# Placement of the second operand transpose inside the first unit of the retention and pooling output projections on the tensor engine

A Trainium2 kernel in raw Bass, reviewed for correctness before it was run.

## The reference

~~~python
import math
import jax, jax.numpy as jnp
from jax import lax
import numpy as np
D_MODEL = 2048
BATCH = 1
SEQ = 256
DEPTH = 2
N_MIXERS = 2
N_RET_LAYERS = (DEPTH + 1) // 2
N_POOL_LAYERS = DEPTH // 2
EPS = 1e-6
N_RET_HEADS = 8
RET_QK_DIM = D_MODEL
RET_V_DIM = 2 * D_MODEL
RET_HEAD_QK = RET_QK_DIM // N_RET_HEADS
RET_HEAD_V = RET_V_DIM // N_RET_HEADS
RET_GATE_DIM = RET_V_DIM
RET_IN_COLS = 2 * RET_QK_DIM + RET_V_DIM + RET_GATE_DIM
RET_CHUNK = 128
ROPE_BASE = 10000.0
POOL_WIDTH = 2 * D_MODEL
POOL_WINDOWS = (2, 4, 8, 16)
POOL_GROUPS = len(POOL_WINDOWS)
POOL_GROUP_DIM = POOL_WIDTH // POOL_GROUPS
def rms_norm(x, g):
    xf = x.astype(jnp.float32)
    y = xf * lax.rsqrt(jnp.mean(xf * xf, axis=-1, keepdims=True) + EPS)
    return (y * g.astype(jnp.float32)).astype(x.dtype)
def rope(x, seq_len):
    d = x.shape[-1]
    half = d // 2
    inv = ROPE_BASE ** (-jnp.arange(half, dtype=jnp.float32) / half)
    ang = jnp.arange(seq_len, dtype=jnp.float32)[:, None] * inv[None, :]
    cos = jnp.cos(ang)[None, :, None, :]
    sin = jnp.sin(ang)[None, :, None, :]
    x1, x2 = x[..., :half], x[..., half:]
    return jnp.concatenate([x1 * cos - x2 * sin, x1 * sin + x2 * cos], axis=-1)
def retention_log_decay():
    h = jnp.arange(N_RET_HEADS, dtype=jnp.float32)
    return jnp.log1p(-jnp.exp2(-5.0 - h))
def chunkwise_retention(q, k, v):
    B, S, H, dk = q.shape
    dv = v.shape[-1]
    C = RET_CHUNK
    NC = S // C
    lg = retention_log_decay()
    idx = jnp.arange(C, dtype=jnp.float32)
    diff = idx[:, None] - idx[None, :]
    mask = jnp.where(diff[None] >= 0,
                     jnp.exp(jnp.maximum(diff, 0.0)[None] * lg[:, None, None]), 0.0)
    q_decay = jnp.exp((idx[None, :] + 1.0) * lg[:, None])
    k_decay = jnp.exp((C - 1.0 - idx[None, :]) * lg[:, None])
    chunk_decay = jnp.exp(C * lg)
    def to_chunks(t):
        return t.reshape(B, NC, C, H, t.shape[-1]).transpose(1, 0, 3, 2, 4)
    qc, kc, vc = to_chunks(q), to_chunks(k), to_chunks(v)
    def body(state, inp):
        qi, ki, vi = inp
        scores = jnp.einsum('bhid,bhjd->bhij', qi, ki) * mask[None]
        inner = jnp.einsum('bhij,bhje->bhie', scores, vi)
        cross = jnp.einsum('bhid,bhde->bhie', qi * q_decay[None, :, :, None], state)
        new_state = (chunk_decay[None, :, None, None] * state
                     + jnp.einsum('bhjd,bhje->bhde', ki * k_decay[None, :, :, None], vi))
        return new_state, inner + cross
    state0 = jnp.zeros((B, H, dk, dv), jnp.float32)
    _, out = lax.scan(body, state0, (qc, kc, vc))
    return out.transpose(1, 0, 3, 2, 4).reshape(B, S, H, dv)
def retention_layer(x, g_norm, w_in, gn, w_out):
    B, S, _ = x.shape
    h = rms_norm(x, g_norm)
    p = h @ w_in
    q, k, v, z = jnp.split(p, [RET_QK_DIM, 2 * RET_QK_DIM, 2 * RET_QK_DIM + RET_V_DIM], axis=-1)
    q = rope(q.astype(jnp.float32).reshape(B, S, N_RET_HEADS, RET_HEAD_QK), S)
    k = rope(k.astype(jnp.float32).reshape(B, S, N_RET_HEADS, RET_HEAD_QK), S) * (RET_HEAD_QK ** -0.5)
    v = v.astype(jnp.float32).reshape(B, S, N_RET_HEADS, RET_HEAD_V)
    o = chunkwise_retention(q, k, v)
    mu = jnp.mean(o, axis=-1, keepdims=True)
    var = jnp.mean(jnp.square(o - mu), axis=-1, keepdims=True)
    o = ((o - mu) * lax.rsqrt(var + EPS)).reshape(B, S, RET_V_DIM) * gn.astype(jnp.float32)
    o = o.astype(x.dtype) * jax.nn.silu(z)
    return o @ w_out
def pooling_layer(x, g_norm, w_in, w_grp, b_grp, scale, w_out):
    B, S, _ = x.shape
    h = rms_norm(x, g_norm)
    p = h @ w_in
    u, z = jnp.split(p, [POOL_WIDTH], axis=-1)
    u = u.reshape(B, S, POOL_GROUPS, POOL_GROUP_DIM)
    uf = u.astype(jnp.float32)
    cs = jnp.concatenate([jnp.zeros((B, 1, POOL_GROUPS, POOL_GROUP_DIM), jnp.float32),
                          jnp.cumsum(uf, axis=1)], axis=1)
    t = jnp.arange(S)
    pooled = []
    for gi, w in enumerate(POOL_WINDOWS):
        lo = jnp.maximum(t + 1 - w, 0)
        cnt = jnp.minimum(t + 1, w).astype(jnp.float32)[None, :, None]
        win_sum = cs[:, 1:, gi] - jnp.take(cs[:, :, gi], lo, axis=1)
        pooled.append(win_sum / cnt)
    pooled = jnp.stack(pooled, axis=2)
    mix = (pooled - uf).astype(x.dtype)
    mix = jnp.einsum('bsgc,gcd->bsgd', mix, w_grp) + b_grp
    mix = mix.reshape(B, S, POOL_WIDTH) * scale
    return (mix * jax.nn.silu(z)) @ w_out
def first_inputs(seed: int = 0) -> dict:
    key = jax.random.key(seed)
    ks = jax.random.split(key, 13)
    f32 = jnp.float32
    nr, npl = N_RET_LAYERS, N_POOL_LAYERS
    return {
        "x": jax.random.normal(ks[0], (BATCH, SEQ, D_MODEL), f32),
        "ret_norm": 1.0 + 0.05 * jax.random.normal(ks[1], (nr, D_MODEL), f32),
        "ret_w_in": jax.random.normal(ks[2], (nr, D_MODEL, RET_IN_COLS), f32) * D_MODEL ** -0.5,
        "ret_gn": 1.0 + 0.05 * jax.random.normal(ks[3], (nr, RET_V_DIM), f32),
        "ret_w_out": jax.random.normal(ks[4], (nr, RET_V_DIM, D_MODEL), f32) * RET_V_DIM ** -0.5,
        "pool_norm": 1.0 + 0.05 * jax.random.normal(ks[5], (npl, D_MODEL), f32),
        "pool_w_in": jax.random.normal(ks[6], (npl, D_MODEL, 2 * POOL_WIDTH), f32) * D_MODEL ** -0.5,
        "pool_w_grp": jax.random.normal(ks[7], (npl, POOL_GROUPS, POOL_GROUP_DIM, POOL_GROUP_DIM), f32) * POOL_GROUP_DIM ** -0.5,
        "pool_b_grp": 0.01 * jax.random.normal(ks[8], (npl, POOL_GROUPS, POOL_GROUP_DIM), f32),
        "pool_scale": 1.0 + 0.1 * jax.random.normal(ks[9], (npl, POOL_WIDTH), f32),
        "pool_w_out": jax.random.normal(ks[10], (npl, POOL_WIDTH, D_MODEL), f32) * POOL_WIDTH ** -0.5,
        "final_norm": 1.0 + 0.05 * jax.random.normal(ks[11], (D_MODEL,), f32),
    }
def first_block(x, ret_norm, ret_w_in, ret_gn, ret_w_out, pool_norm, pool_w_in,
              pool_w_grp, pool_b_grp, pool_scale, pool_w_out, final_norm):
    h = x
    for i in range(DEPTH):
        j = i // N_MIXERS
        if i % N_MIXERS == 0:
            h = h + retention_layer(h, ret_norm[j], ret_w_in[j], ret_gn[j], ret_w_out[j])
        else:
            h = h + pooling_layer(h, pool_norm[j], pool_w_in[j], pool_w_grp[j],
                                  pool_b_grp[j], pool_scale[j], pool_w_out[j])
    return rms_norm(h, final_norm)
DEPTH_2 = 1
Q_BLOCK = 128
ROPE_THETA = 10000.0
NORM_EPS = 1e-6
MLA_HEADS = 8
MLA_NOPE_DIM = 128
MLA_ROPE_DIM = 64
MLA_V_DIM = 128
MLA_Q_LORA = 512
MLA_KV_LORA = 256
MLA_OUT = MLA_HEADS * MLA_V_DIM
DIFF_HEADS = 4
DIFF_HEAD_DIM = 128
DIFF_V_DIM = 2 * DIFF_HEAD_DIM
DIFF_W = DIFF_HEADS * 2 * DIFF_HEAD_DIM
DIFF_OUT = DIFF_HEADS * DIFF_V_DIM
MIX_WIDTH = MLA_OUT + DIFF_OUT
IN_SPLITS = (MLA_Q_LORA, MLA_KV_LORA, MLA_ROPE_DIM, DIFF_W, DIFF_W, DIFF_W)
IN_WIDTH = sum(IN_SPLITS)
MEM_TOKENS = 256
X_HEADS = 4
X_HEAD_DIM = 128
X_WIDTH = X_HEADS * X_HEAD_DIM
FFN_HIDDEN = int(math.ceil(8 * D_MODEL / 3 / 256) * 256)
def rms_norm_2(x, g, eps=NORM_EPS):
    xf = x.astype(jnp.float32)
    y = xf * lax.rsqrt(jnp.mean(xf * xf, axis=-1, keepdims=True) + eps)
    return (y * g.astype(jnp.float32)).astype(x.dtype)
def rope_tables(positions, dim):
    inv_freq = ROPE_THETA ** (-jnp.arange(0, dim, 2, dtype=jnp.float32) / dim)
    ang = positions.astype(jnp.float32)[..., None] * inv_freq
    return jnp.cos(ang), jnp.sin(ang)
def apply_rope(t, cos, sin):
    shp = cos.shape[:2] + (1,) * (t.ndim - 3) + cos.shape[-1:]
    c, s = cos.reshape(shp), sin.reshape(shp)
    half = t.shape[-1] // 2
    t1 = t[..., :half].astype(jnp.float32)
    t2 = t[..., half:].astype(jnp.float32)
    return jnp.concatenate([t1 * c - t2 * s, t1 * s + t2 * c], axis=-1).astype(t.dtype)
def _to_blocks(t):
    b, s = t.shape[:2]
    return jnp.moveaxis(t.reshape((b, s // Q_BLOCK, Q_BLOCK) + t.shape[2:]), 1, 0)
def _from_blocks(t):
    t = jnp.moveaxis(t, 0, 1)
    return t.reshape((t.shape[0], t.shape[1] * t.shape[2]) + t.shape[3:])
def mla_attention(q_nope, q_rope, k_nope, k_rope, v):
    scale = (MLA_NOPE_DIM + MLA_ROPE_DIM) ** -0.5
    def block(qs):
        qn_b, qr_b = qs
        s = (jnp.einsum('bqhd,bkhd->bhqk', qn_b, k_nope)
             + jnp.einsum('bqhr,bkr->bhqk', qr_b, k_rope))
        p = jax.nn.softmax(s.astype(jnp.float32) * scale, axis=-1).astype(v.dtype)
        return jnp.einsum('bhqk,bkhd->bqhd', p, v)
    return _from_blocks(lax.map(block, (_to_blocks(q_nope), _to_blocks(q_rope))))
def diff_attention(q1, q2, k1, k2, v, lam):
    scale = DIFF_HEAD_DIM ** -0.5
    def block(qs):
        q1_b, q2_b = qs
        p1 = jax.nn.softmax(jnp.einsum('bqhd,bkhd->bhqk', q1_b, k1).astype(jnp.float32) * scale, axis=-1)
        p2 = jax.nn.softmax(jnp.einsum('bqhd,bkhd->bhqk', q2_b, k2).astype(jnp.float32) * scale, axis=-1)
        p = (p1 - lam * p2).astype(v.dtype)
        return jnp.einsum('bhqk,bkhe->bqhe', p, v)
    return _from_blocks(lax.map(block, (_to_blocks(q1), _to_blocks(q2))))
def second_inputs(seed: int = 0) -> dict:
    key = jax.random.key(seed)
    ks = iter(jax.random.split(key, 40))
    def dense(shape):
        return jax.random.normal(next(ks), shape, jnp.float32) * (shape[-2] ** -0.5)
    def gain(n):
        return 1.0 + 0.02 * jax.random.normal(next(ks), (DEPTH_2, n), jnp.float32)
    x = jax.random.normal(next(ks), (BATCH, SEQ, D_MODEL), jnp.float32)
    mem = jax.random.normal(next(ks), (BATCH, MEM_TOKENS, D_MODEL), jnp.float32)
    offsets = jax.random.randint(next(ks), (BATCH, 1), 0, 1024, dtype=jnp.int32)
    positions = jnp.arange(SEQ, dtype=jnp.int32)[None, :] + offsets
    return {
        "x": x,
        "mem": mem,
        "positions": positions,
        "g_mix": gain(D_MODEL),
        "w_in": dense((DEPTH_2, D_MODEL, IN_WIDTH)),
        "g_q_lat": gain(MLA_Q_LORA),
        "w_uq": dense((DEPTH_2, MLA_Q_LORA, MLA_HEADS * (MLA_NOPE_DIM + MLA_ROPE_DIM))),
        "g_kv_lat": gain(MLA_KV_LORA),
        "w_ukv": dense((DEPTH_2, MLA_KV_LORA, MLA_HEADS * (MLA_NOPE_DIM + MLA_V_DIM))),
        "lambda_q1": 0.1 * jax.random.normal(next(ks), (DEPTH_2, DIFF_HEAD_DIM), jnp.float32),
        "lambda_k1": 0.1 * jax.random.normal(next(ks), (DEPTH_2, DIFF_HEAD_DIM), jnp.float32),
        "lambda_q2": 0.1 * jax.random.normal(next(ks), (DEPTH_2, DIFF_HEAD_DIM), jnp.float32),
        "lambda_k2": 0.1 * jax.random.normal(next(ks), (DEPTH_2, DIFF_HEAD_DIM), jnp.float32),
        "g_diff_sub": gain(DIFF_V_DIM),
        "w_out": dense((DEPTH_2, MIX_WIDTH, D_MODEL)),
        "g_xattn": gain(D_MODEL),
        "g_mem": gain(D_MODEL),
        "w_xq": dense((DEPTH_2, D_MODEL, X_WIDTH)),
        "w_xk": dense((DEPTH_2, D_MODEL, X_WIDTH)),
        "w_xv": dense((DEPTH_2, D_MODEL, X_WIDTH)),
        "w_xo": dense((DEPTH_2, X_WIDTH, D_MODEL)),
        "g_ffn": gain(D_MODEL),
        "w_gate": dense((DEPTH_2, D_MODEL, FFN_HIDDEN)),
        "w_up": dense((DEPTH_2, D_MODEL, FFN_HIDDEN)),
        "w_down": dense((DEPTH_2, FFN_HIDDEN, D_MODEL)),
        "g_final": 1.0 + 0.02 * jax.random.normal(next(ks), (D_MODEL,), jnp.float32),
    }
def second_block(x, mem, positions, g_mix, w_in, g_q_lat, w_uq, g_kv_lat, w_ukv,
              lambda_q1, lambda_k1, lambda_q2, lambda_k2, g_diff_sub, w_out,
              g_xattn, g_mem, w_xq, w_xk, w_xv, w_xo,
              g_ffn, w_gate, w_up, w_down, g_final):
    b, s, _ = x.shape
    m_len = mem.shape[1]
    cos_r, sin_r = rope_tables(positions, MLA_ROPE_DIM)
    cos_d, sin_d = rope_tables(positions, DIFF_HEAD_DIM)
    split_pts = [int(v) for v in np.cumsum(IN_SPLITS)[:-1]]
    for layer in range(DEPTH_2):
        h = rms_norm_2(x, g_mix[layer])
        proj = h @ w_in[layer]
        c_q, c_kv, k_rope, dq, dk, dv = jnp.split(proj, split_pts, axis=-1)
        q = (rms_norm_2(c_q, g_q_lat[layer]) @ w_uq[layer]).reshape(b, s, MLA_HEADS, MLA_NOPE_DIM + MLA_ROPE_DIM)
        q_nope = q[..., :MLA_NOPE_DIM]
        q_rope = apply_rope(q[..., MLA_NOPE_DIM:], cos_r, sin_r)
        kv = (rms_norm_2(c_kv, g_kv_lat[layer]) @ w_ukv[layer]).reshape(b, s, MLA_HEADS, MLA_NOPE_DIM + MLA_V_DIM)
        k_nope, v_mla = kv[..., :MLA_NOPE_DIM], kv[..., MLA_NOPE_DIM:]
        k_rope = apply_rope(k_rope, cos_r, sin_r)
        out_mla = mla_attention(q_nope, q_rope, k_nope, k_rope, v_mla).reshape(b, s, MLA_OUT)
        dq = apply_rope(dq.reshape(b, s, DIFF_HEADS, 2, DIFF_HEAD_DIM), cos_d, sin_d)
        dk = apply_rope(dk.reshape(b, s, DIFF_HEADS, 2, DIFF_HEAD_DIM), cos_d, sin_d)
        dv = dv.reshape(b, s, DIFF_HEADS, DIFF_V_DIM)
        lambda_init = 0.8 - 0.6 * math.exp(-0.3 * layer)
        lam = (jnp.exp(jnp.sum(lambda_q1[layer].astype(jnp.float32) * lambda_k1[layer].astype(jnp.float32)))
               - jnp.exp(jnp.sum(lambda_q2[layer].astype(jnp.float32) * lambda_k2[layer].astype(jnp.float32)))
               + lambda_init)
        o_diff = diff_attention(dq[..., 0, :], dq[..., 1, :], dk[..., 0, :], dk[..., 1, :], dv, lam)
        o_diff = rms_norm_2(o_diff, g_diff_sub[layer], eps=1e-5) * (1.0 - lambda_init)
        out_diff = o_diff.reshape(b, s, DIFF_OUT)
        x = x + jnp.concatenate([out_mla, out_diff], axis=-1) @ w_out[layer]
        hx = rms_norm_2(x, g_xattn[layer])
        hm = rms_norm_2(mem, g_mem[layer])
        xq = (hx @ w_xq[layer]).reshape(b, s, X_HEADS, X_HEAD_DIM)
        xk = (hm @ w_xk[layer]).reshape(b, m_len, X_HEADS, X_HEAD_DIM)
        xv = (hm @ w_xv[layer]).reshape(b, m_len, X_HEADS, X_HEAD_DIM)
        sc = jnp.einsum('bqhd,bkhd->bhqk', xq, xk).astype(jnp.float32) * (X_HEAD_DIM ** -0.5)
        p = jax.nn.softmax(sc, axis=-1).astype(xv.dtype)
        xo = jnp.einsum('bhqk,bkhd->bqhd', p, xv).reshape(b, s, X_WIDTH)
        x = x + xo @ w_xo[layer]
        hf = rms_norm_2(x, g_ffn[layer])
        x = x + (jax.nn.silu(hf @ w_gate[layer]) * (hf @ w_up[layer])) @ w_down[layer]
    return rms_norm_2(x, g_final)
def setup_inputs(seed=0):
    out = dict(first_inputs(seed))
    for name, value in second_inputs(seed + 1).items():
        if name != "x":
            out[name + "_2"] = value
    return out
def reference(
    x, ret_norm, ret_w_in, ret_gn, ret_w_out, pool_norm, pool_w_in, pool_w_grp, pool_b_grp,
    pool_scale, pool_w_out, final_norm, mem_2, positions_2, g_mix_2, w_in_2, g_q_lat_2, w_uq_2,
    g_kv_lat_2, w_ukv_2, lambda_q1_2, lambda_k1_2, lambda_q2_2, lambda_k2_2, g_diff_sub_2,
    w_out_2, g_xattn_2, g_mem_2, w_xq_2, w_xk_2, w_xv_2, w_xo_2, g_ffn_2, w_gate_2, w_up_2,
    w_down_2, g_final_2,
):
    x = first_block(
        x, ret_norm, ret_w_in, ret_gn, ret_w_out, pool_norm, pool_w_in, pool_w_grp, pool_b_grp,
        pool_scale, pool_w_out, final_norm,
    )
    return second_block(
        x, mem_2, positions_2, g_mix_2, w_in_2, g_q_lat_2, w_uq_2, g_kv_lat_2, w_ukv_2,
        lambda_q1_2, lambda_k1_2, lambda_q2_2, lambda_k2_2, g_diff_sub_2, w_out_2, g_xattn_2,
        g_mem_2, w_xq_2, w_xk_2, w_xv_2, w_xo_2, g_ffn_2, w_gate_2, w_up_2, w_down_2, g_final_2,
    )
_drawn_inputs = setup_inputs
def setup_inputs(seed=0):
    import zlib
    import numpy as np
    out = dict(_drawn_inputs(seed))
    spreads = {}
    factors = {'pool_b_grp': 5.028,
     'g_mix_2': 3.021,
     'g_q_lat_2': 8.0,
     'g_kv_lat_2': 8.0,
     'lambda_k1_2': 8.0,
     'g_diff_sub_2': 4.928,
     'g_xattn_2': 8.0,
     'g_mem_2': 8.0,
     'g_ffn_2': 4.295,
     'g_final_2': 2.738}
    for name, (base, spread) in spreads.items():
        noise = np.random.default_rng([zlib.crc32(name.encode()), seed]).standard_normal(out[name].shape)
        drawn = base * np.exp(spread * noise) if base else spread * noise
        out[name] = __import__('jax').numpy.asarray(drawn.astype(out[name].dtype))
    for name, factor in factors.items():
        out[name] = (out[name] * factor).astype(out[name].dtype)
    return out
~~~

## The kernel before

This version passed the check below.

Parts that the change does not touch are left out, as marked.

~~~python
import math
from contextlib import ExitStack
import concourse.bass as bass
from concourse import mybir
import numpy as np
F32 = mybir.dt.float32
F32R = mybir.dt.float32r
I32 = mybir.dt.int32
ACT = mybir.ActivationFunctionType
ALU = mybir.AluOpType
AXX = mybir.AxisListType.X
P = 128
SEQ = 256
TT = SEQ // P
D = 2048
KT = D // P
NB = 512
UK = 4
RAW = 4
HS = 4
LS = 4
EPS = 1e-6
RET_HEADS, RET_DK, RET_DV = 8, 256, 512
RET_PAIRS = RET_HEADS // 2
POOL_GROUPS, POOL_GW = 4, 1024
POOL_WINDOWS = (2, 4, 8, 16)
FFN = 5632
FC = FFN // NB
MLA_HEADS, MLA_NOPE, MLA_ROPE, MLA_V = 8, 128, 64, 128
Q_LORA, KV_LORA = 512, 256
DIFF_HEADS, DIFF_D, DIFF_V = 4, 128, 256
X_HEADS, X_D = 4, 128
LAMBDA_INIT = 0.8 - 0.6 * math.exp(-0.3 * 0)
COL_CKV, COL_DQ = Q_LORA, Q_LORA + KV_LORA + MLA_ROPE
CKV_N = KV_LORA + MLA_ROPE
G_RET, G_GN, G_POOL, G_PS, G_FN = 0, 16, 48, 64, 96
G_MIX, G_XA, G_MEM, G_FFN, G_QL, G_KVL, G_DF = 0, 16, 32, 48, 64, 68, 70
TWO_PI = 2.0 * math.pi
PI_A = 6.28125
PI_B = float(np.float32(round((TWO_PI - PI_A) * 2 ** 17) / 2 ** 17))
PI_C = float(np.float32(TWO_PI - PI_A - PI_B))
ROUND = 12582912.0
PI_SAFE = 3.1415925
# ... lines 44 to 74 left out
def build(nc, x, ret_norm, ret_w_in, ret_gn, ret_w_out, pool_norm, pool_w_in, pool_w_grp, pool_b_grp,
# ... lines 76 to 79 left out
    with ExitStack() as ctx:
        def sb(name, shape, dt=F32):
            return ctx.enter_context(nc.sbuf_tensor(name, shape, dt))
        def sem(name):
            return ctx.enter_context(nc.semaphore(name))
        def stage(*tensors):
            with ExitStack() as st:
                made = [st.enter_context(nc.sbuf_tensor(t[0], t[1], t[2] if len(t) > 2 else F32)) for t in tensors]
# ... lines 88 to 91 left out
        X = sb("X", [P, TT, D])
# ... lines 93 to 114 left out
        SQ = stat[:, 0:8].rearrange("p (t c) -> p t c", t=TT)
        SS = stat[:, 8:10]
        MS = stat[:, 10:12]
        RS = stat[:, 12:14]
        RSK = stat[:, 14:16]
        R1 = stat[:, 16:18]
        R2 = stat[:, 18:20]
        RM = stat[:, 20:22]
        RQ = stat[:, 22:24]
        RKV = stat[:, 24:26]
        BN = stat[:, 26:38].rearrange("p (t s) -> p t s", t=TT)
        MV = stat[:, 38:46].rearrange("p (h t s) -> p h t s", h=2, t=TT)
        VR = stat[:, 46:50]
        GS = stat[:, 50:54]
        DS = stat[:, 54:62]
        DI = stat[:, 62:70]
        DR = stat[:, 70:78]
        MX = stat[:, 78:86].rearrange("p (n t) -> p n t", n=4)
        SUM = stat[:, 86:94].rearrange("p (n t) -> p n t", n=4)
        RP = stat[:, 94:102].rearrange("p (n t) -> p n t", n=4)
        RL = stat[:, 102:104]
        LSUM = stat[:, 104:106]
        LEXP = stat[:, 106:108]
        NLAM = stat[:, 108:109]
        POSF = stat[:, 110:112]
        TOP = stat[:, 112:114]
# ... lines 141 to 165 left out
        def bank(name):
            return ctx.enter_context(nc.psum_tensor(name, [P, NB], F32))
# ... lines 168 to 190 left out
        RU, RJ, RG, RQ_, RA = 0, 0, 8, 8, 3
# ... lines 192 to 197 left out
        PU, PJ, PG, PQ = OUT1_U + 8, OUT1_J + 4, OUT1_G + 12, OUT1_Q + 12
# ... lines 199 to 204 left out
        WU, WJ, WG, WQ = OUT2_U + 8, OUT2_J + 4, OUT2_G + 12, OUT2_Q + 12
        W_COLS = [COL_DQ + NB * n for n in (0, 2, 1, 3, 4, 5)] + [0, COL_CKV]
        DP_G, CQ_G, CKV_G, KR_G = (WG + 8, WG + 9, WG + 10, WG + 13), WG + 11, WG + 14, WG + 15
        CQ_Q, CKV_Q, DO_Q = WQ, WQ + 2, WQ + 3
        DA = RA + 6 * RET_PAIRS
        S_AT, PV_AT = (0, 2, 5, 8), (4, 7, 10, 11)
        MU, MJ, MG = WU + 32, WJ + 8, WG + 16
        TQ_G, TK_G, DO_G = (MG, MG + 2, MG + 4, MG + 7), (MG + 10, MG + 12, MG + 14, MG + 15), (MG + 6, MG + 9, MG + 11, MG + 13)
        OUTD_U, OUTD_J = MU + 6, MJ + 8
        LG, LQ, LA = MG + 16, WQ + 7, DA + 12
        OUT3_U, OUT3_J, OUT3_G, OUT3_Q = OUTD_U + 8, OUTD_J + 4, LG + 12, LQ + 4
        OUT3_ORDER = [(0, 0), (1, 0), (0, 1), (1, 1), (2, 0), (2, 1), (3, 0), (3, 1)]
        XU, XJ, XA = OUT3_U + 8, OUT3_J + 4, LA + 8
        XKU, XVU = XU + 4, XU + 8
        MEM_G, MEM_Q = OUT3_G + 8, OUT3_Q + 8
        XQ_G, XK_G = MEM_G + 8, MEM_G + 10
        XLG, XLQ = XK_G + 2, MEM_Q + 8
        OUT4_U, OUT4_J, OUT4_G, OUT4_Q = XU + 12, XJ + 3, XLG + 6, XLQ + 2
        FU, FJ, FG, FQ = OUT4_U + 4, OUT4_J + 4, OUT4_G + 8, OUT4_Q + 8
# ... lines 224 to 227 left out
        DOWN_U, DOWN_J = FU - 4 + 12 * FC, FJ - 4 + 6 * FC
        DOWN_G, DOWN_Q = FG - 2 + 2 * FC, FQ - 2 + 2 * FC
        SQUARES = [0] + [int(v) for v in np.cumsum([8, 8, 8, 8, 8, 2, 2, 8, 8, 8, 8])]
        def turned_behind(c, units):
            return (2 * units, 3 * units, 4 * units, 4 * units + 1)[c]
        def wait_job(eng, U_end):
# ... lines 234 to 237 left out
        def _(sp):
            def load(U, src, k=UK, n=NB):
# ... lines 240 to 244 left out
                sp.dma_start(dst[:, 0:k, 0:n], src).then_inc(raw_landed[U % RAW], 16)
            def rows(w, k0, col, n=NB, k=UK):
                return w[bass.ds(k0, k * P), bass.ds(col, n)].rearrange("(k p) n -> p k n", p=P)
            w_ret, w_ro, w_pi, w_po = ret_w_in[0], ret_w_out[0], pool_w_in[0], pool_w_out[0]
# ... lines 249 to 266 left out
            def ret_turn(i, first):
                U, _, _, _, A = ret_at(None if first else i)
# ... lines 269 to 282 left out
                U = U + 8
                if not first:
# ... lines 285 to 287 left out
                    U = U + 8
# ... lines 289 to 298 left out
            def pool_turn(i, first):
                U, J, _, _ = pool_at(None if first else i)
# ... lines 301 to 309 left out
                U = U + 16
                if not first:
# ... lines 312 to 314 left out
                    U = U + 8
# ... lines 316 to 346 left out
            def ffn_turn(i, first):
                U = ffn_at(None if first else i)[0]
# ... lines 349 to 354 left out
                U = U + 4
                if not first:
                    for j in range(4):
                        load(U + j, rows(w_down[0], c * NB - NB, NB * j))
                    U = U + 4
# ... lines 360 to 374 left out
        def _(act):
            counted = Steps(act, squares)
            def sum_of_squares(src, n, to):
                if counted.pos.at:
                    counted.wait()
                counted.mark(act.activation(junk[:, 0:n], src, ACT.Square, accum_out=to))
            def split_hi(U, n=NB, halves=(0, 1), across=False):
                act.wait_ge(raw_landed[U % RAW], (U // RAW).value(16, 16))
                for h in halves:
# ... lines 384 to 408 left out
            def turn_two(G, c, gain, col):
# ... lines 410 to 412 left out
                square(X, c)
            def turn_tail(U, G, gain, col, units, ahead):
                for n in range(4 * units + 4):
                    if n >= ahead:
# ... lines 417 to 434 left out
            def ret_turn(i, first):
                U, J, G, _, _ = ret_at(None if first else i)
# ... lines 437 to 444 left out
                U = U + 4
# ... lines 446 to 452 left out
                U, J = U + 4, J + 1
                if not first:
# ... lines 455 to 459 left out
                    U, J = U + 8, J + 4
                for u in range(4):
                    split_hi(U + u)
                    if u == 1 and first:
                        drain(J, U, lambda t: rkn[:, t, :], RSK)
                U, J = U + 4, J + 1
# ... lines 466 to 469 left out
                U, J = U + 4, J + 1
# ... lines 471 to 481 left out
                U, J = U + 4, J + 1
# ... lines 483 to 489 left out
            with act.Fori(1, RET_PAIRS) as i:
                ret_turn(i, False)
            split_hi(Pos(OUT1_U))
            split_hi(Pos(OUT1_U + 1))
# ... lines 494 to 500 left out
            def pool_turn(i, first):
                U, J, G, _ = pool_at(None if first else i)
# ... lines 503 to 507 left out
                U = U + 4
# ... lines 509 to 515 left out
                if not first:
                    G = G + 4
                U, J = U + 4, J + 1
# ... lines 519 to 524 left out
                U, J = U + 4, J + 1
# ... lines 526 to 531 left out
                U, J = U + 4, J + 1
# ... lines 533 to 538 left out
            with act.Fori(1, POOL_GROUPS) as i:
                pool_turn(i, False)
            split_hi(Pos(OUT2_U))
            split_hi(Pos(OUT2_U + 1))
# ... lines 543 to 567 left out
            def diff_out(h):
                A = DA + PV_AT[h]
# ... lines 570 to 575 left out
            for j in range(2, 8):
                J = Pos(WJ + j - 1)
                for u in range(4):
                    split_hi(Pos(WU + 4 * j + u), n=CKV_N if j == 7 else NB)
                    if u == 1:
                        U = Pos(WU + 4 * j)
# ... lines 582 to 601 left out
            def drain_keys(j):
                J = Pos(MJ + 4 + j)
# ... lines 604 to 628 left out
            root(DR, DI, 7)
            split_hi(Pos(MU + 4), halves=(0,), across=True)
            drain_queries(3)
            split_hi(Pos(MU + 4), halves=(1,), across=True)
            drain_keys(0)
            group_split(Pos(DO_G[0]), ah, 0, gain_df, 0)
            split_hi(Pos(MU + 5), halves=(0,), across=True)
            group_split(Pos(DO_G[1]), ah, 2, gain_df, 0)
            split_hi(Pos(MU + 5), halves=(1,), across=True)
            drain_keys(1)
            group_split(Pos(DO_G[2]), ah, 4, gain_df, 0)
            for n in range(11):
# ... lines 641 to 643 left out
                if n == 0:
                    group_split(Pos(DO_G[3]), ah, 6, gain_df, 0)
                if n >= 4 and n % 2 == 0:
                    k = (n - 4) // 2
                    group_split(Pos(LG + 3 * k + 2), mh, 2 * k)
# ... lines 649 to 689 left out
            def ffn_turn(i, first):
                U, J, G, _ = ffn_at(None if first else i)
# ... lines 692 to 696 left out
                U = U + 4
                if not first:
# ... lines 699 to 702 left out
                    U = U + 4
                for u in range(4):
                    split_hi(U + u)
                    if first and u == 1:
                        drain(J, U, lambda t: sg[:, t, :], RS, ACT.Silu)
            ffn_turn(0, True)
            with act.Fori(1, FC) as i:
                ffn_turn(i, False)
            split_hi(Pos(DOWN_U))
            for k in range(2):
# ... lines 713 to 725 left out
        def _(dve):
            steps = Steps(dve, dve_step)
            def then(ins):
                steps.mark(ins)
                steps.wait()
            def split_lo(U, n=NB, halves=(0, 1), across=False):
                for h in halves:
                    dve.wait_ge(hi_ready, U.value(2, h + 1))
                    if not (U.i is None and U.at * 2 + h < LS):
                        dve.wait_ge(half_used, U.value(2, h - LS + 1))
                    src = raw[:, U % RAW, :, h, :] if across else raw[:, U % RAW, h, :, 0:n]
                    dve.tensor_tensor(lo[:, (U.at * 2 + h) % LS, :, 0:n], src,
                                      hi[:, (U.at * 2 + h) % HS, :, 0:n].bitcast(F32), ALU.subtract).then_inc(lo_ready, 1)
            def group_low(G, Q, dst, high, k, gain=None, col=0):
                dve.wait_ge(group_hi, Q.value(plus=1))
                b = gbank[G % 2]
                if gain is None:
                    dve.tensor_tensor(dst[:, k:k + 2, :], b[:, :].rearrange("p (k s) -> p k s", k=2),
                                      high[:, k:k + 2, :].bitcast(F32), ALU.subtract).then_inc(group_done, 1)
# ... lines 745 to 764 left out
            def turn_two(G, Q, c, gain, col):
                for k in range(2):
                    g = 2 * c + k
                    group_low(G + g, Q + g, xl, xh, 2 * g, gain, col + 2 * g)
            def turn_tail(U, J, G, Q, gain, col, units, ahead, crossed=0):
                for n in range(4 * units + 4):
                    if n >= ahead:
                        split_lo(U + n)
                    for j in range(4):
                        end = units * (j + 1) + (crossed if j == 0 else 0)
                        if n == end:
                            accumulate(J + j, U + end, j)
                    for c in range(4):
                        if n - 1 == turned_behind(c, units):
                            turn_two(G, Q, c, gain, col)
            dve.wait_ge(att_filled, 1)
# ... lines 781 to 853 left out
            def ret_turn(i, first):
                U, J, G, Q, A = ret_at(None if first else i)
                I = Pos(0, None if first else i, 1)
# ... lines 857 to 867 left out
                U = U + 4
                split_lo(U)
                split_lo(U + 1)
                if not first:
                    for k in range(2, 4):
                        group_low(G + k, Q + k, al, ah, 2 * k, gain_cur, 2 * k)
                    G = G + 4
# ... lines 875 to 882 left out
                U, J = U + 4, J + 1
                JK = J
                if not first:
# ... lines 886 to 890 left out
                    U, J = U + 8, J + 4
# ... lines 892 to 904 left out
                U, J = U + 4, J + 1
# ... lines 906 to 913 left out
                U, J = U + 4, J + 1
# ... lines 915 to 923 left out
                U, J = U + 4, J + 1
# ... lines 925 to 934 left out
            RET_STEPS = 6 + 1 + 2 * 4 + 1
            ret_turn(0, True)
            with dve.Fori(1, RET_PAIRS) as i:
                steps.enter(i, 1, RET_STEPS)
                ret_turn(i, False)
            steps.leave(RET_PAIRS - 1)
            split_lo(Pos(OUT1_U))
# ... lines 942 to 960 left out
            def pool_turn(i, first):
                U, J, G, Q = pool_at(None if first else i)
                I = Pos(0, None if first else i, 1)
# ... lines 964 to 971 left out
                U = U + 4
                split_lo(U)
                split_lo(U + 1)
                if not first:
                    for k in range(2, 4):
                        group_low(G + k, Q + k, al, ah, 2 * k, gain_cur, 2 * k)
                    G, Q = G + 4, Q + 4
                split_lo(U + 2)
                split_lo(U + 3)
                U = U + 4
# ... lines 982 to 986 left out
                U, J = U + 8, J + 4
                if not first:
# ... lines 989 to 993 left out
                    U, J = U + 8, J + 4
# ... lines 995 to 998 left out
                U, JG = U + 2, J
# ... lines 1000 to 1003 left out
                JZ = J - (2 if first else 6)
                group_out(0, JG, U, JZ)
            pool_turn(0, True)
            with dve.Fori(1, POOL_GROUPS) as i:
                steps.enter(i, 1, 3)
                pool_turn(i, False)
            steps.leave(POOL_GROUPS - 1)
            split_lo(Pos(OUT2_U))
# ... lines 1012 to 1032 left out
            def rope2(src, tiles, n, half, c0, tmp):
                T = tiles.stop - tiles.start
# ... lines 1035 to 1077 left out
            for j in range(2, 8):
                for u in range(4):
                    split_lo(Pos(WU + 4 * j + u), n=CKV_N if j == 7 else NB)
                    at = (j, u)
                    if u == 0 and j <= 5:
                        turned_block(j - 2)
                    if at in ((4, 1), (4, 3), (6, 0), (7, 0)):
                        diff_max({(4, 1): 0, (4, 3): 1, (6, 0): 2, (7, 0): 3}[at])
                    if u == 1 and j <= 4:
                        rope_block(j - 1)
                    if at in ((4, 2), (5, 0), (6, 1), (7, 1)):
# ... lines 1089 to 1123 left out
            for h in range(DIFF_HEADS):
# ... lines 1125 to 1127 left out
                ins.then_inc(o_scaled, 1)
            split_lo(Pos(MU + 4), halves=(0,), across=True)
            turned_queries(1)
            rope_queries(2)
            split_lo(Pos(MU + 4), halves=(1,), across=True)
            turned_queries(2)
            diff_low(0)
            rope_queries(3)
            split_lo(Pos(MU + 5), halves=(0,), across=True)
            turned_queries(3)
            diff_low(1)
            split_lo(Pos(MU + 5), halves=(1,), across=True)
            turned_keys(0)
            diff_low(2)
            for n in range(11):
# ... lines 1143 to 1145 left out
                if n == 0:
                    diff_low(3)
                if n >= 4 and n % 2 == 0:
                    k = (n - 4) // 2
                    group_low(Pos(LG + 3 * k + 2), Pos(LQ + k), ml, mh, 2 * k)
# ... lines 1151 to 1155 left out
                if 1 <= n <= MLA_HEADS:
                    softmax_norm(LA + n - 1, 8 + n - 1, mp[:, (n - 1) % 2]).then_inc(probs, 1)
                if n % 2 == 0 and 2 <= n <= 8:
                    accumulate(Pos(OUTD_J + n // 2 - 1), Pos(OUTD_U + n), n // 2 - 1)
            turn_tail(Pos(OUT3_U), Pos(OUT3_J), Pos(OUT3_G), Pos(OUT3_Q), gain2, G_XA, 2, 3, crossed=1)
# ... lines 1161 to 1203 left out
            def ffn_turn(i, first):
                U, J, G, Q = ffn_at(None if first else i)
# ... lines 1206 to 1213 left out
                U, J = U + 4, J + 1
                if not first:
# ... lines 1216 to 1219 left out
                    U, J = U + 4, J + 4
                for u in range(4):
                    split_lo(U + u)
                    if u == 1 and not first:
                        accumulate(J - 1, U, 3)
                    if u == 1:
                        wait_drained(dve, J - (1 if first else 5))
            ffn_turn(0, True)
            with dve.Fori(1, FC) as i:
                ffn_turn(i, False)
            split_lo(Pos(DOWN_U))
            hidden(Pos(DOWN_J - 1), Pos(DOWN_U))
# ... lines 1232 to 1234 left out
                dve.wait_ge(squares, SQUARES[10] + TT * (c + 1))
                for t in range(TT):
                    xs = X[:, t, NB * c:NB * (c + 1)]
                    ins = dve.tensor_tensor(xs, xs, gfb[:, NB * c:NB * (c + 1)], ALU.mult)
                return ins
            dve.wait_ge(gf_in, 16)
            for j in range(4):
                if j < 3:
                    split_lo(Pos(DOWN_U + j + 1))
                accumulate(Pos(DOWN_J + j), Pos(DOWN_U + j + 1), j)
                if j:
                    times_g(j - 1)
            invert(11)
            times_g(3).then_inc(x_renewed, 1)
            dve.wait_ge(x_renewed, 5)
            dve.wait_ge(rms_ready, 11)
            for c in range(4):
                xs = X[:, 0, NB * c:NB * (c + 1)]
                dve.tensor_scalar(xs, xs, RS[:, 0:1], None, ALU.mult).then_inc(out_ready[0], 1)
        @block.tensor
        def _(pe):
            def unit(U, J, oh, ol, k0, start=False, stop=False, n=NB, groups=None, halves=(0, 1)):
                if start and not (J.i is None and J.at < 2):
                    pe.wait_ge(drained[J % 2], (J // 2).value())
                for h in halves:
                    if groups is not None:
                        pe.wait_ge(group_done, (groups[h] if isinstance(groups, tuple) else groups + h).value(plus=1))
                    H = U.at * 2 + h
                    first, last = start and h == halves[0], stop and h == halves[-1]
                    pe.wait_ge(hi_ready, U.value(2, h + 1))
                    for k in range(2):
                        for t in range(TT):
                            kt, ts = k0 + 2 * h + k, slice(P * t, P * (t + 1))
                            o, w = pair[J % 2][t][:, 0:n], hi[:, H % HS, k, 0:n]
                            pe.matmul(o, oh[:, kt, ts], w, start=first and k == 0, stop=False)
                            pe.matmul(o, ol[:, kt, ts], w, start=False, stop=False)
                    pe.wait_ge(lo_ready, U.value(2, h + 1))
                    for k in range(2):
                        for t in range(TT):
                            kt, ts = k0 + 2 * h + k, slice(P * t, P * (t + 1))
                            ins = pe.matmul(pair[J % 2][t][:, 0:n], oh[:, kt, ts], lo[:, H % LS, k, 0:n],
                                            start=False, stop=last and k == 1)
                    ins.then_inc(half_used, 1)
            def group_free(G):
                if not (G.i is None and G.at < 2):
                    pe.wait_ge(group_done, G.value(plus=-1))
            def att_free(A):
# ... lines 1282 to 1317 left out
            def values(A, hd):
                att_free(A)
                pe.matmul(abank[A % 2][:, :], sT[:, hd, 0:P], rv[:, hd, 0, :], start=True, stop=True).then_inc(att_filled, 1)
                A = A + 1
                att_free(A)
                pe.matmul(abank[A % 2][:, :], sT[:, hd, P:SEQ], rv[:, hd, 0, :], start=True, stop=False)
                pe.matmul(abank[A % 2][:, :], sT[:, hd, SEQ:3 * P], rv[:, hd, 1, :], start=False, stop=True).then_inc(att_filled, 1)
            def ret_turn(i, first):
                U, J, G, _, A = ret_at(None if first else i)
                I = Pos(0, None if first else i, 1)
                for u in range(4):
                    unit(U + u, J, xh, xl, 4 * u, start=u == 0, stop=u == 3, groups=Pos(2 * u) if first else None)
                    if first and u < 2:
                        pe.wait_ge(x_in[2 + u], 16)
                        turn_x(Pos(0), 2 + u)
                    if first and u == 2:
                        turn_gains()
                    if not first and u == 2:
                        pe.wait_ge(gates, I.value(2, -1))
                        turn_block(G, lambda t: rg[:, 0, t, :])
                U, J = U + 4, J + 1
                for u in range(4):
                    unit(U + u, J, xh, xl, 4 * u, start=u == 0, stop=u == 3)
                    if not first and u == 0:
                        pe.wait_ge(gates, I.value(2))
                        turn_block(G + 2, lambda t: rg[:, 1, t, :])
                U, J = U + 4, J + 1
                if not first:
                    for j in range(4):
                        for u in range(2):
                            unit(U + (2 * j + u), J + j, ah, al, 4 * u, start=u == 0, stop=u == 1,
                                 groups=G + 2 * u if j == 0 else None)
                    U, J, G = U + 8, J + 4, G + 4
                for j in range(2):
                    for u in range(4):
                        unit(U + u, J, xh, xl, 4 * u, start=u == 0, stop=u == 3)
                        if u == 1:
                            pe.wait_ge(roped, I.value(2, j + 1))
                            turn_block(G + 2 * j, (lambda t: rqn[:, t, :]) if j == 0 else (lambda t: rkn[:, t, :]))
                    U, J = U + 4, J + 1
                pe.wait_ge(group_done, (G + 4).value())
                scores(A, 0)
                scores(A + 1, 1)
                JV = J
                for j in range(2):
                    for u in range(4):
                        unit(U + u, J, xh, xl, 4 * u, start=u == 0, stop=u == 3)
                        if u == 2 - j:
                            wait_drained(pe, JV - 2 + j)
                            if j == 0:
                                pe.wait_ge(att_read, (A + 2).value())
                            values(A + (2 + 2 * j), j)
                    U, J = U + 4, J + 1
            ret_turn(0, True)
            with pe.Fori(1, RET_PAIRS) as i:
                ret_turn(i, False)
            def out_and_turn(U, J, G, units, oh=ah, ol=al, k0=0, awaited=lambda j, u: None, behind=lambda n: None,
                             order=None):
                order = order or [(j, u) for j in range(4) for u in range(units)]
                for n, (j, u) in enumerate(order):
                    unit(U + n, J + j, oh, ol, k0 + 4 * u, start=u == 0, stop=u == units - 1, groups=awaited(j, u))
                    behind(n)
                    if j >= 2 and u == 0:
                        wait_drained(pe, J + (j - 2))
                        turn_x(G, j - 2)
            def turn_gated(hd):
                pe.wait_ge(gates, 2 * RET_PAIRS - 1 + hd)
                turn_block(Pos(OUT1_G + 2 * hd), lambda t: rg[:, hd, t, :])
            def first_job(U, J, G, JD, behind=lambda u: None):
                for u in range(4):
                    unit(U + u, J, xh, xl, 4 * u, start=u == 0, stop=u == 3, groups=G + 2 * u)
                    if u < 2:
                        wait_drained(pe, JD + (2 + u))
                        turn_x(G, 2 + u)
                    behind(u)
            turn_gated(0)
            out_and_turn(Pos(OUT1_U), Pos(OUT1_J), Pos(OUT1_G + 4), 2,
                         awaited=lambda j, u: Pos(OUT1_G + 2 * u) if j == 0 else None,
                         behind=lambda n: turn_gated(1) if n == 0 else None)
            def pool_mix(G, c):
                for g in range(2):
                    group_free(G + g)
                    for n in range(2):
                        b = gbank[(G + g) % 2]
                        ch = slice(P * (2 * g + n), P * (2 * g + n + 1))
                        pe.matmul(b[:, SEQ * n:SEQ * (n + 1)], un[:, c, 0, ch], bnd[:, 0:SEQ], start=True, stop=False)
                        ins = pe.matmul(b[:, SEQ * n + P:SEQ * (n + 1)], un[:, c, 1, ch], bnd[:, SEQ:3 * P], start=False, stop=True)
                    ins.then_inc(group_filled, 1)
            def pool_turn(i, first):
                U, J, G, _ = pool_at(None if first else i)
                I = Pos(0, None if first else i, 1)
                if first:
                    first_job(U, J, G - 8, Pos(OUT1_J))
                else:
                    for u in range(4):
                        unit(U + u, J, xh, xl, 4 * u, start=u == 0, stop=u == 3)
                        if u == 2:
                            wait_drained(pe, J - 2)
                            turn_block(G, lambda t: pg[:, 0, t, :])
                U, J = U + 4, J + 1
                for u in range(4):
                    unit(U + u, J, xh, xl, 4 * u, start=u == 0, stop=u == 3)
                    if not first and u == 0:
                        wait_drained(pe, J - 2)
                        turn_block(G + 2, lambda t: pg[:, 1, t, :])
                U, J = U + 4, J + 1
                GO = G
                if not first:
                    G = G + 4
                for j in range(2):
                    for u in range(4):
                        unit(U + u, J, xh, xl, 4 * u, start=u == 0, stop=u == 3)
                        if u == 2:
                            if j == 0:
                                pe.wait_ge(band_in, I.value(16, 16))
                            wait_drained(pe, J - 2)
                            pool_mix(G + 2 * j, j)
                    U, J = U + 4, J + 1
                if not first:
                    for j in range(4):
                        for u in range(2):
                            unit(U + (2 * j + u), J + j, ah, al, 4 * u, start=u == 0, stop=u == 1,
                                 groups=GO + 2 * u if j == 0 else None)
                    U, J = U + 8, J + 4
                for j in range(2):
                    for u in range(2):
                        unit(U + (2 * j + u), J + j, mh, ml, 4 * u, start=u == 0, stop=u == 1,
                             groups=G + 2 * u if j == 0 else None)
            pool_turn(0, True)
            with pe.Fori(1, POOL_GROUPS) as i:
                pool_turn(i, False)
            def turn_mixed(r):
                wait_drained(pe, Pos(OUT2_J - 2 + r))
                turn_block(Pos(OUT2_G + 2 * r), lambda t: pg[:, r, t, :])
            turn_mixed(0)
            out_and_turn(Pos(OUT2_U), Pos(OUT2_J), Pos(OUT2_G + 4), 2,
                         awaited=lambda j, u: Pos(OUT2_G + 2 * u) if j == 0 else None,
                         behind=lambda n: turn_mixed(1) if n == 0 else None)
            first_job(Pos(WU), Pos(WJ), Pos(OUT2_G + 4), Pos(OUT2_J))
            def diff_scores(h):
                for c in range(2):
                    A = Pos(DA + S_AT[h] + c)
                    att_free(A)
                    for t in range(TT):
                        ins = pe.matmul(abank[A % 2][:, SEQ * t:SEQ * (t + 1)], dqT[:, 2 * h + c, P * t:P * (t + 1)],
                                        dkT[:, 2 * h + c, :], start=True, stop=True)
                    ins.then_inc(att_filled, 1)
            def turn_probs(G, n, p):
                pe.wait_ge(probs, n + 1)
                turn(G, lambda t, c: p[:, t, P * c:P * (c + 1)])
            def diff_values(h):
                pe.wait_ge(group_done, DP_G[h] + 1)
                A = Pos(DA + PV_AT[h])
                att_free(A)
                for t in range(TT):
                    for kk in range(TT):
                        ins = pe.matmul(abank[A % 2][:, SEQ * t:SEQ * (t + 1)], dpT[:, kk, P * t:P * (t + 1)],
                                        dvn[:, kk, DIFF_V * h:DIFF_V * (h + 1)], start=kk == 0, stop=kk == 1)
                ins.then_inc(att_filled, 1)
            def turn_diff_probs(h):
                turn_probs(Pos(DP_G[h]), h, dp[:, h % 2, 0])
            def behind_input(j, u):
                if u == 3 and j <= 4:
                    pe.wait_ge(w_roped, j)
                    turn_block(Pos(WG + 2 * (j - 1)), lambda t: wn[:, (j - 1) % 2, t, :])
# ... lines 1483 to 1510 left out
            for j in range(1, 8):
                for u in range(4):
                    unit(Pos(WU + 4 * j + u), Pos(WJ + j), xh, xl, 4 * u, start=u == 0, stop=u == 3, n=CKV_N if j == 7 else NB)
                    behind_input(j, u)
            def turn_queries(j):
# ... lines 1516 to 1524 left out
            for j in range(4):
                unit(Pos(MU + j), Pos(MJ + j), mh, ml, 0, start=True, stop=True, n=384, groups=Pos(CQ_G))
                if j == 0:
                    diff_values(3)
# ... lines 1529 to 1539 left out
            for j in range(4):
                h = j % 2
                unit(Pos(MU + 4 + j // 2), Pos(MJ + 4 + j), mh, ml, 4 - 2 * h, start=True, stop=True, halves=(h,))
                if j < 2:
                    turn_queries(2 + j)
# ... lines 1545 to 1547 left out
            def mla_score(h, b):
                for t in range(TT):
                    o, q = b[:, SEQ * t:SEQ * (t + 1)], slice(P * t, P * (t + 1))
                    pe.matmul(o, qnT[:, h, q], knT[:, h, :], start=True, stop=False)
                    ins = pe.matmul(o, qrT[:, h, q], krT[:, :], start=False, stop=True)
                return ins
            def x_score(h, b):
# ... lines 1555 to 1583 left out
            for n in range(8):
                j, u = n // 2, n % 2
                unit(Pos(OUTD_U + n), Pos(OUTD_J + j), ah, al, 4 * u, start=u == 0, stop=u == 1)
                behind_output(n)
            out_and_turn(Pos(OUT3_U), Pos(OUT3_J), Pos(OUT3_G), 2, mh, ml,
                         awaited=lambda j, u: (Pos(LG + 6 * u + 2), Pos(LG + 6 * u + 5)) if j == 0 else None,
                         behind=lambda n: behind_output(8 + n), order=OUT3_ORDER)
            def turn_memory(c):
                pe.wait_ge(mem_in[c], 16)
                turn_block(Pos(MEM_G + 2 * c), lambda t: memn[:, t, :], NB * c)
            first_job(Pos(XU), Pos(XJ), Pos(OUT3_G), Pos(OUT3_J), behind=lambda u: turn_memory(u - 2) if u >= 2 else None)
            for n, U in enumerate((XKU, XVU)):
                for u in range(4):
                    oh, ol = (ah, al) if u < 2 else (mh, ml)
                    unit(Pos(U + u), Pos(XJ + 1 + n), oh, ol, 4 * (u % 2), start=u == 0, stop=u == 3,
                         groups=Pos(MEM_G + 2 * u) if n == 0 else None)
                    if n == 0 and u < 2:
                        turn_memory(2 + u)
                    elif n == 0 and u == 2:
                        wait_drained(pe, Pos(XJ))
                        turn_block(Pos(XQ_G), lambda t: xqn[:, t, :])
                    elif n == 1 and u == 0:
                        wait_drained(pe, Pos(XJ + 1))
                        turn_block(Pos(XK_G), lambda t: xkn[:, t, :])
                    elif n == 1 and u in (1, 2):
                        pe.wait_ge(group_done, XK_G + 2)
                        for h in range(2 * u - 2, 2 * u):
# ... lines 1611 to 1624 left out
            def ffn_turn(i, first):
                U, J, G, _ = ffn_at(None if first else i)
                if first:
                    first_job(U, J, Pos(OUT4_G), Pos(OUT4_J))
                else:
                    for u in range(4):
                        unit(U + u, J, xh, xl, 4 * u, start=u == 0, stop=u == 3)
                        if u == 2:
                            wait_drained(pe, J - 1)
                            turn_block(G, lambda t: fg[:, t, :])
                U, J = U + 4, J + 1
                if not first:
                    for j in range(4):
                        unit(U + j, J + j, ah, al, 0, start=True, stop=True, groups=G if j == 0 else None)
                    U, J = U + 4, J + 4
                for u in range(4):
                    unit(U + u, J, xh, xl, 4 * u, start=u == 0, stop=u == 3)
            ffn_turn(0, True)
            with pe.Fori(1, FC) as i:
                ffn_turn(i, False)
            wait_drained(pe, Pos(DOWN_J - 1))
            turn_block(Pos(DOWN_G), lambda t: fg[:, t, :])
            for j in range(4):
                unit(Pos(DOWN_U + j), Pos(DOWN_J + j), ah, al, 0, start=True, stop=True, groups=Pos(DOWN_G) if j == 0 else None)
_INS = ["x", "ret_norm", "ret_w_in", "ret_gn", "ret_w_out", "pool_norm", "pool_w_in", "pool_w_grp",
        "pool_b_grp", "pool_scale", "pool_w_out", "final_norm", "mem_2", "positions_2", "g_mix_2", "w_in_2",
# ... lines 1651 to 1678 left out
def kernel(**inputs):
# ... lines 1680 to 1682 left out
    from concourse.bass_utils import run_bass_kernel_spmd as _run
    nc = _bacc.Bacc("TRN2", target_bir_lowering=False, num_devices=1)
    arrays, args = {}, []
    given = [(n, _np.ascontiguousarray(inputs[n])) for n in _INS] + list(shape_constants().items())
    for name, a in given:
        arrays[f"in_{name}"] = a
        args.append(nc.dram_tensor(f"in_{name}", a.shape, _mybir.dt.from_np(a.dtype), kind="ExternalInput").ap())
    args.append(nc.dram_tensor("out_0", (1, SEQ, D), _mybir.dt.float32, kind="ExternalOutput").ap())
# ... lines 1691 to 1694 left out
~~~

## The change

After the retention loop and after the pooling loop, the output projection needs two blocks transposed before its first job can finish. The change gives `unit` and `out_and_turn` an optional `between` hook, which runs between the two halves of the first weight unit. `turn_gated(1)` and `turn_mixed(1)` move into that hook from behind the whole unit. The second pair of groups is thus filled earlier, and ScalarE and VectorE can split them while TensorE still works on the second half.

~~~diff
--- before.py
+++ after.py
@@ -1252,12 +1252,14 @@
                 xs = X[:, 0, NB * c:NB * (c + 1)]
                 dve.tensor_scalar(xs, xs, RS[:, 0:1], None, ALU.mult).then_inc(out_ready[0], 1)
         @block.tensor
         def _(pe):
-            def unit(U, J, oh, ol, k0, start=False, stop=False, n=NB, groups=None, halves=(0, 1)):
+            def unit(U, J, oh, ol, k0, start=False, stop=False, n=NB, groups=None, halves=(0, 1), between=None):
                 if start and not (J.i is None and J.at < 2):
                     pe.wait_ge(drained[J % 2], (J // 2).value())
                 for h in halves:
+                    if h and between is not None:
+                        between()
                     if groups is not None:
                         pe.wait_ge(group_done, (groups[h] if isinstance(groups, tuple) else groups + h).value(plus=1))
                     H = U.at * 2 + h
                     first, last = start and h == halves[0], stop and h == halves[-1]
@@ -1371,12 +1373,13 @@
             ret_turn(0, True)
             with pe.Fori(1, RET_PAIRS) as i:
                 ret_turn(i, False)
             def out_and_turn(U, J, G, units, oh=ah, ol=al, k0=0, awaited=lambda j, u: None, behind=lambda n: None,
-                             order=None):
+                             order=None, between=None):
                 order = order or [(j, u) for j in range(4) for u in range(units)]
                 for n, (j, u) in enumerate(order):
-                    unit(U + n, J + j, oh, ol, k0 + 4 * u, start=u == 0, stop=u == units - 1, groups=awaited(j, u))
+                    unit(U + n, J + j, oh, ol, k0 + 4 * u, start=u == 0, stop=u == units - 1, groups=awaited(j, u),
+                         between=between if n == 0 else None)
                     behind(n)
                     if j >= 2 and u == 0:
                         wait_drained(pe, J + (j - 2))
                         turn_x(G, j - 2)
@@ -1392,9 +1395,9 @@
                     behind(u)
             turn_gated(0)
             out_and_turn(Pos(OUT1_U), Pos(OUT1_J), Pos(OUT1_G + 4), 2,
                          awaited=lambda j, u: Pos(OUT1_G + 2 * u) if j == 0 else None,
-                         behind=lambda n: turn_gated(1) if n == 0 else None)
+                         between=lambda: turn_gated(1))
             def pool_mix(G, c):
                 for g in range(2):
                     group_free(G + g)
                     for n in range(2):
@@ -1451,9 +1454,9 @@
                 turn_block(Pos(OUT2_G + 2 * r), lambda t: pg[:, r, t, :])
             turn_mixed(0)
             out_and_turn(Pos(OUT2_U), Pos(OUT2_J), Pos(OUT2_G + 4), 2,
                          awaited=lambda j, u: Pos(OUT2_G + 2 * u) if j == 0 else None,
-                         behind=lambda n: turn_mixed(1) if n == 0 else None)
+                         between=lambda: turn_mixed(1))
             first_job(Pos(WU), Pos(WJ), Pos(OUT2_G + 4), Pos(OUT2_J))
             def diff_scores(h):
                 for c in range(2):
                     A = Pos(DA + S_AT[h] + c)
~~~

## The check

The check is the build for the chip, then a run in the instruction-level simulator with its race detector on. The run must end, and the outputs must be finite and agree with the reference within bounds. The ways it can end:

A. it passes
B. a data race: two accesses to the same memory (SBUF, PSUM or DRAM) that nothing orders, a PSUM bank conflict among them
C. a semaphore race: a wait that different increments can meet, or an increment or clear that is not ordered with a wait and can change what the wait sees
D. deadlock or hang: instructions wait on each other for ever, whether the build finds the cycle, the simulator stops, or the run times out
E. NaN or inf turns up in an output or on the way
F. wrong values: finite, but they differ from the reference by more than the check allows
G. a read of memory that was never written or still holds another tile's data, or an access out of bounds
H. the build refuses the kernel: no space, an operand or instruction that the hardware rules do not allow, or a check of the builder such as low-precision accumulation
I. the chip stops the program with an error

## The review, before the run

Only the order of PE instructions changes. For each projection the order was: turn block 0, unit 0 half 0, half 1, turn block 1, unit 1. It is now: turn block 0, half 0, turn block 1, half 1, unit 1. No semaphore gains or loses an increment.

**Python.** `if h and between is not None` fires once, at h = 1, because the call uses the default `halves=(0, 1)`. `out_and_turn` passes the hook only at `n == 0`. Other callers get None. Both lambdas name functions defined above them.

**Group counts.** Write g for `OUT1_G`.
- Half 0 waits for `group_done` ≥ g+1, and half 1 for ≥ g+2.
- Going by `group_free`, filling g+2 needs ≥ g+1, which half 0 has already awaited.
- Filling g+3 needs ≥ g+2, which half 1 awaits anyway.
- Groups g and g+1 are filled by `turn_gated(0)` before the unit, so neither wait points forward.
- Unit 1 waits for g+3 and g+4, both filled earlier than before.

**The new edge.** Half 1 of unit 0 now also waits for `gates` ≥ 8, or in pooling for job `OUT2_J - 1` to be drained. A deadlock needs an engine that waits for that half's `half_used` before it produces the gate or the drain.
- With LS = 4, `split_lo` of half H waits for half H−4. With a = 2·`OUT1_U`, units `OUT1_U` and `OUT1_U + 1` (halves a to a+3) need only halves up to a−1, all from before the projection.
- The first split that needs half a+1 is the second half of `OUT1_U + 2`. The ACT ring has HS = 4, so the same bound is expected there.
- ACT visibly splits two units after each loop. DVE visibly starts with one.
- In the loop the second gate must reach PE behind unit 0 of the second job, so DVE produces it early. In the old order a tail that gated only after splitting a third unit would already have delayed unit 1.
- Even if ACT split `OUT1_U + 2` before group g+2, half 1 does not need g+2 to be split.
- For pooling, `group_out` of the last job needs that job's halves, all before `OUT2_U`. `drained` for it cannot depend on the new unit unless DVE has run three units ahead.

The tail bodies of DVE and ACT are left out, so this place deserves the least trust.

**PSUM.** The transposes write `gbank`, and the open accumulation is in `pair[J % 2]`, which are different banks. Block 1 already ran inside the open accumulation, since `stop` is set only at u = 1. The `first` flag stays on half 0, so no start flag is added. A `gbank` is refilled only after `group_done`, which DVE raises in `group_low` after waiting for ACT's `group_hi`.

**SBUF.** Groups g+2 and g+3 land in `ah`/`al` tiles 4 to 7, and unit 0 reads tiles 0 to 3. Earlier readers of tiles 4 to 7 on PE are the last loop trip's output units, before `turn_gated(0)` in PE order. `rg[:, 1]` and `pg[:, 1]` are still read behind the same waits. They are read earlier than before, so a later overwrite ordered by `half_used` stays ordered. The hi and lo slots are guarded by explicit `half_used` waits. No visible reader infers the end of half 1 from `group_filled`.

**Semaphores.** All waits are `wait_ge` on counters. Their visible producers run in order: `group_done` and `lo_ready` from DVE, `half_used` from PE.

**Numerics.** The matmuls into each accumulator keep their order and operands. Nothing new is read uninitialised, because half 1 keeps its `group_done`, `hi_ready` and `lo_ready` waits.

Chances: A 92%, B 1.5%, C 0.5%, D 4.5%, E 0.3%, F 0.5%, G 0.3%, H 0.3%, I 0.1%.

Forecast: A

## The result

The version passed the check.

## Which parts matter

Each of these was run through the same check:

- the change without its part at lines 1260 to 1260 (from `if groups is not None:`) of the kernel before: deadlocked ("DeadlockException: Deadlock detected! / simulate(): machine quiescent with 13 timeline(s) still parked — deadlock: /   core 0 I-13512: parked on SemWait { wait: SyncWait { sync_type: semaphore, id: 96, ant_name: Some("barrier_Pool_Activation_PE_DVE_SP_gather"), wait_mode: sem_ge_imm, wait_value: Some(4), wait_reg: None }, receive_overhead_ns: 8 }")

## Why

The change reorders TensorE work around the retention and pooling output projections and adds no semaphore operation. The old order was block 0, unit 0 half 0, half 1, block 1, unit 1. The new order is block 0, half 0, block 1, half 1, unit 1. The check passed with this order.

**The hook must fire exactly once.** `if h and between is not None:` is true only at h = 1. The call in `out_and_turn` leaves `halves` at its default `(0, 1)`, and `between=between if n == 0 else None` limits it to the first unit.

The run without that call shows that it cannot be left out; a second call was not run. It ended in "Deadlock detected!" with 13 timelines parked. `turn_gated(1)` is then passed but never called.

In PE's code order, half 1 of unit 0 is served by `turn_gated(0)`. Next, unit 1 passes `Pos(OUT1_G + 2 * u)` with u = 1, so with g = `OUT1_G` its first half waits for `group_done` ≥ g+3. Only group g+2 can bring the count there, and nothing fills it. The printed message names only a parked barrier wait, so PE's place is read from the code.

**The counts.** `group_free` waits for `G.value(plus=-1)`. Filling g+2 needs g+1, which half 0 awaited. Filling g+3 needs g+2, which is group g+1, filled before the unit. Neither wait points at later PE work.

**The new dependence.** Half a+1, with a = 2·`OUT1_U`, now stands behind the wait for `gates` ≥ 2·4 − 1 + 1 = 8. After the pooling loop it stands behind the drain of job `OUT2_J - 1`.

The wait `U.value(2, h - LS + 1)` with LS = 4 lets VectorE split `OUT1_U` and `OUT1_U + 1` on halves used before the projection. `OUT1_U + 2` needs a+1 uses for its first half and a+2 for its second. Code that made the gate wait for that second half would close a cycle (not run). The pass shows that the left-out tails do not do so.

**PSUM.** The transposes fill `gbank`, while the open sum lies in `pair[J % 2]`. The PSUM page of the Trainium skill says a `first_mm` matmul clears bits only in its own bank. Block 1 already ran inside the open group before the change, because `stop` comes at u = 1. The hook adds no start flag to the sum, since `first` stays with half 0.

**SBUF and numerics.** Unit 0 reads tiles 0 to 3 of `ah` and `al`, and block 1 leads to tiles 4 to 7. The matmuls into each accumulator keep their order and operands.

**Not settled.** The part-removed run shows that the call is needed, not that its place between the halves matters. By the code PE would stop at the retention projection, so that run does not test the pooling hook separately. No timing is shown, so any gain is open. The producer of `gates` and the tails of ScalarE and VectorE are not printed.

## On a chip

The simulator pass does not show how the moved transposes run on a chip or whether they save time; no chip run is shown. The PSUM page of the Trainium skill says that two engines on one bank and quadrant at once raise a collision error and can corrupt data. Against that the code relies, among other waits, on those for `group_done`, `group_hi` and `drained`.

## The review in hindsight

The forecast of a pass was right. Two steps decided it. The group counts showed that the group waits of block 1 are for groups g and g+1, both filled before the unit. The ring arithmetic with LS = 4 put the first split that needs half a+1 at the second half of `OUT1_U + 2`. The review also checked that the hook fires once, and the run without the call showed how much rests on that.

One statement goes further than the printed code: "so DVE produces it early". No printed line increments `gates`, so its producer could only be guessed. The review did say that the tails were left out and called that place the least trustworthy, and its 4.5% for a deadlock matched that doubt.

## What to carry to other kernels

When work moves into an optional hook, count how often the hook is called on every path: here the version that passed the hook without calling it deadlocked. When a wait moves earlier on one engine, list what that engine now publishes later, and check with the ring depth whether the awaited producer needs any of it first. A run that fails with the hook call removed shows that the call is needed, but says nothing of whether its position helps.
